# Rotary-angle set-up moved from kernel start to just before the dense FFN, routing scratch columns repacked, and attention PE/ACT order changed with the rotation kept in one PSUM bank

A Trainium2 kernel in raw Bass, reviewed for correctness before it was run.

## The reference

~~~python
import jax, jax.numpy as jnp
from jax import lax
import numpy as np
D_MODEL = 1024
BATCH = 1
SEQ = 256
DEPTH = 2
N_A = (DEPTH + 1) // 2
N_B = DEPTH // 2
D_RNN = D_MODEL
N_RNN_BLOCKS = 8
RNN_BLOCK = D_RNN // N_RNN_BLOCKS
CONV_WIDTH = 4
LRU_C = 8.0
N_HEADS = 16
N_KV_HEADS = 4
HEAD_DIM = 64
GROUP = N_HEADS // N_KV_HEADS
Q_DIM = N_HEADS * HEAD_DIM
KV_DIM = N_KV_HEADS * HEAD_DIM
WINDOW = 128
ATTN_BLOCK = 128
ROPE_THETA = 500000.0
ROT_DIM = HEAD_DIM // 4
D_FF = 3584
N_EXPERTS = 8
TOP_K = 2
EPS = 1e-6
NEG_INF = -1e30
kernel_name = "hybrid_rglru_swa_sink_moe_trunk"
def rmsnorm(t, g):
    tf = t.astype(jnp.float32)
    tf = tf * lax.rsqrt(jnp.mean(tf * tf, axis=-1, keepdims=True) + EPS)
    return (tf * g.astype(jnp.float32)).astype(t.dtype)
def rope_tables(positions):
    inv_freq = ROPE_THETA ** (-jnp.arange(0, ROT_DIM, 2, dtype=jnp.float32) / ROT_DIM)
    ang = positions.astype(jnp.float32)[..., None] * inv_freq
    return jnp.cos(ang)[:, :, None, :], jnp.sin(ang)[:, :, None, :]
def apply_partial_rope(t, cos, sin):
    rot, keep = t[..., :ROT_DIM].astype(jnp.float32), t[..., ROT_DIM:]
    t1, t2 = rot[..., :ROT_DIM // 2], rot[..., ROT_DIM // 2:]
    rot = jnp.concatenate([t1 * cos - t2 * sin, t2 * cos + t1 * sin], axis=-1).astype(t.dtype)
    return jnp.concatenate([rot, keep], axis=-1)
def rglru_mixer(h, w_in, conv_w, conv_b, w_a, b_a, w_x, b_x, lam, w_out):
    B, S, _ = h.shape
    proj = h @ w_in
    y_branch, x_branch = jnp.split(proj, 2, axis=-1)
    y_branch = jax.nn.gelu(y_branch, approximate=True)
    xp = jnp.pad(x_branch, ((0, 0), (CONV_WIDTH - 1, 0), (0, 0)))
    xc = conv_b + sum(xp[:, k:k + S] * conv_w[k] for k in range(CONV_WIDTH))
    xb = xc.reshape(B, S, N_RNN_BLOCKS, RNN_BLOCK)
    r = jax.nn.sigmoid(jnp.einsum('bsnc,ncd->bsnd', xb, w_a).reshape(B, S, D_RNN) + b_a)
    i = jax.nn.sigmoid(jnp.einsum('bsnc,ncd->bsnd', xb, w_x).reshape(B, S, D_RNN) + b_x)
    log_a = -LRU_C * r.astype(jnp.float32) * jax.nn.softplus(-lam.astype(jnp.float32))
    a = jnp.exp(log_a)
    gated_x = jnp.sqrt(-jnp.expm1(2.0 * log_a)) * (i * xc).astype(jnp.float32)
    def combine(left, right):
        a1, b1 = left
        a2, b2 = right
        return a1 * a2, a2 * b1 + b2
    _, hs = lax.associative_scan(combine, (a, gated_x), axis=1)
    return (hs.astype(h.dtype) * y_branch) @ w_out
def swa_sink_mixer(h, cos, sin, w_qkv, b_qkv, sinks, w_o, b_o):
    B, S, _ = h.shape
    nb = S // ATTN_BLOCK
    qkv = h @ w_qkv + b_qkv
    q, k, v = jnp.split(qkv, [Q_DIM, Q_DIM + KV_DIM], axis=-1)
    q = apply_partial_rope(q.reshape(B, S, N_HEADS, HEAD_DIM), cos, sin)
    k = apply_partial_rope(k.reshape(B, S, N_KV_HEADS, HEAD_DIM), cos, sin)
    v = v.reshape(B, S, N_KV_HEADS, HEAD_DIM)
    qb = q.reshape(B, nb, ATTN_BLOCK, N_KV_HEADS, GROUP, HEAD_DIM)
    kb = k.reshape(B, nb, ATTN_BLOCK, N_KV_HEADS, HEAD_DIM)
    vb = v.reshape(B, nb, ATTN_BLOCK, N_KV_HEADS, HEAD_DIM)
    def with_prev(t):
        prev = jnp.pad(t, ((0, 0), (1, 0), (0, 0), (0, 0), (0, 0)))[:, :-1]
        return jnp.concatenate([prev, t], axis=2)
    kc, vc = with_prev(kb), with_prev(vb)
    scores = jnp.einsum('bnqkgd,bnjkd->bnkgqj', qb, kc).astype(jnp.float32) * (HEAD_DIM ** -0.5)
    blk = jnp.arange(nb)[:, None, None]
    qpos = blk * ATTN_BLOCK + jnp.arange(ATTN_BLOCK)[None, :, None]
    kpos = (blk - 1) * ATTN_BLOCK + jnp.arange(2 * ATTN_BLOCK)[None, None, :]
    allowed = (kpos <= qpos) & (kpos > qpos - WINDOW) & (kpos >= 0)
    scores = jnp.where(allowed[None, :, None, None], scores, NEG_INF)
    sink = jnp.broadcast_to(sinks.astype(jnp.float32).reshape(1, 1, N_KV_HEADS, GROUP, 1, 1),
                            scores.shape[:-1] + (1,))
    probs = jax.nn.softmax(jnp.concatenate([scores, sink], axis=-1), axis=-1)[..., :-1]
    o = jnp.einsum('bnkgqj,bnjkd->bnqkgd', probs.astype(vc.dtype), vc).reshape(B, S, Q_DIM)
    return o @ w_o + b_o
def swiglu(h, w_gate, w_up, w_down):
    return (jax.nn.silu(h @ w_gate) * (h @ w_up)) @ w_down
def moe_swiglu(h, w_router, w_gate, w_up, w_down):
    logits = (h @ w_router).astype(jnp.float32)
    top_vals, top_idx = lax.top_k(logits, TOP_K)
    gates = jax.nn.softmax(top_vals, axis=-1)
    comb = jnp.sum(jax.nn.one_hot(top_idx, N_EXPERTS, dtype=jnp.float32) * gates[..., None], axis=-2)
    out = jnp.zeros_like(h)
    for e in range(N_EXPERTS):
        out = out + comb[..., e:e + 1].astype(h.dtype) * swiglu(h, w_gate[e], w_up[e], w_down[e])
    return out
def _normal(k, shape, scale):
    return jax.random.normal(k, shape, jnp.float32) * scale
def setup_inputs(seed: int = 0) -> dict:
    key = jax.random.key(seed)
    ks = jax.random.split(key, 32)
    u = jax.random.uniform(ks[9], (N_A, D_RNN), jnp.float32, 0.9, 0.999)
    s = u ** (1.0 / LRU_C)
    return {
        "x": _normal(ks[0], (BATCH, SEQ, D_MODEL), 1.0),
        "positions": jnp.broadcast_to(jnp.arange(SEQ, dtype=jnp.int32), (BATCH, SEQ)),
        "norm_mix": 1.0 + _normal(ks[1], (DEPTH, D_MODEL), 0.02),
        "norm_ffn": 1.0 + _normal(ks[2], (DEPTH, D_MODEL), 0.02),
        "norm_final": 1.0 + _normal(ks[3], (D_MODEL,), 0.02),
        "lru_w_in": _normal(ks[4], (N_A, D_MODEL, 2 * D_RNN), D_MODEL ** -0.5),
        "lru_conv_w": _normal(ks[5], (N_A, CONV_WIDTH, D_RNN), CONV_WIDTH ** -0.5),
        "lru_conv_b": _normal(ks[6], (N_A, D_RNN), 0.02),
        "lru_w_a": _normal(ks[7], (N_A, N_RNN_BLOCKS, RNN_BLOCK, RNN_BLOCK), RNN_BLOCK ** -0.5),
        "lru_b_a": _normal(ks[8], (N_A, D_RNN), 0.02),
        "lru_w_x": _normal(ks[10], (N_A, N_RNN_BLOCKS, RNN_BLOCK, RNN_BLOCK), RNN_BLOCK ** -0.5),
        "lru_b_x": _normal(ks[11], (N_A, D_RNN), 0.02),
        "lru_lambda": jnp.log(s) - jnp.log1p(-s),
        "lru_w_out": _normal(ks[12], (N_A, D_RNN, D_MODEL), D_RNN ** -0.5),
        "attn_w_qkv": _normal(ks[13], (N_B, D_MODEL, Q_DIM + 2 * KV_DIM), D_MODEL ** -0.5),
        "attn_b_qkv": _normal(ks[14], (N_B, Q_DIM + 2 * KV_DIM), 0.02),
        "attn_sinks": _normal(ks[15], (N_B, N_HEADS), 1.0),
        "attn_w_o": _normal(ks[16], (N_B, Q_DIM, D_MODEL), Q_DIM ** -0.5),
        "attn_b_o": _normal(ks[17], (N_B, D_MODEL), 0.02),
        "ffn_w_gate": _normal(ks[18], (N_A, D_MODEL, D_FF), D_MODEL ** -0.5),
        "ffn_w_up": _normal(ks[19], (N_A, D_MODEL, D_FF), D_MODEL ** -0.5),
        "ffn_w_down": _normal(ks[20], (N_A, D_FF, D_MODEL), D_FF ** -0.5),
        "moe_w_router": _normal(ks[21], (N_B, D_MODEL, N_EXPERTS), D_MODEL ** -0.5),
        "moe_w_gate": _normal(ks[22], (N_B, N_EXPERTS, D_MODEL, D_FF), D_MODEL ** -0.5),
        "moe_w_up": _normal(ks[23], (N_B, N_EXPERTS, D_MODEL, D_FF), D_MODEL ** -0.5),
        "moe_w_down": _normal(ks[24], (N_B, N_EXPERTS, D_FF, D_MODEL), D_FF ** -0.5),
    }
def reference(x, positions, norm_mix, norm_ffn, norm_final,
              lru_w_in, lru_conv_w, lru_conv_b, lru_w_a, lru_b_a, lru_w_x, lru_b_x,
              lru_lambda, lru_w_out,
              attn_w_qkv, attn_b_qkv, attn_sinks, attn_w_o, attn_b_o,
              ffn_w_gate, ffn_w_up, ffn_w_down,
              moe_w_router, moe_w_gate, moe_w_up, moe_w_down):
    cos, sin = rope_tables(positions)
    h = x
    for i in range(DEPTH):
        j = i // 2
        hn = rmsnorm(h, norm_mix[i])
        if i % 2 == 0:
            h = h + rglru_mixer(hn, lru_w_in[j], lru_conv_w[j], lru_conv_b[j], lru_w_a[j], lru_b_a[j],
                                lru_w_x[j], lru_b_x[j], lru_lambda[j], lru_w_out[j])
        else:
            h = h + swa_sink_mixer(hn, cos, sin, attn_w_qkv[j], attn_b_qkv[j], attn_sinks[j],
                                   attn_w_o[j], attn_b_o[j])
        hn = rmsnorm(h, norm_ffn[i])
        if i % 2 == 0:
            h = h + swiglu(hn, ffn_w_gate[j], ffn_w_up[j], ffn_w_down[j])
        else:
            h = h + moe_swiglu(hn, moe_w_router[j], moe_w_gate[j], moe_w_up[j], moe_w_down[j])
    return rmsnorm(h, norm_final)
_drawn_inputs = setup_inputs
def setup_inputs(seed=0):
    import zlib
    import numpy as np
    out = dict(_drawn_inputs(seed))
    spreads = {}
    factors = {'norm_final': 2.996, 'lru_b_a': 8.0, 'lru_b_x': 7.332, 'attn_sinks': 3.223}
    for name, (base, spread) in spreads.items():
        noise = np.random.default_rng([zlib.crc32(name.encode()), seed]).standard_normal(out[name].shape)
        drawn = base * np.exp(spread * noise) if base else spread * noise
        out[name] = __import__('jax').numpy.asarray(drawn.astype(out[name].dtype))
    for name, factor in factors.items():
        out[name] = (out[name] * factor).astype(out[name].dtype)
    return out
~~~

## The kernel before

This version passed the check below.

Parts that the change does not touch are left out, as marked.

~~~python
from contextlib import ExitStack
import numpy as np
import concourse.bass as bass
from concourse import mybir
P = 128
D = 1024
KC = D // P
T = 256
TT = T // P
F = 3584
E = 8
TOPK = 2
CAP = 96
NH, NKV, HD = 16, 4, 64
GROUP = NH // NKV
ROT = HD // 4
THETA = 500000.0
CONV = 4
EPS = 1e-6
NEG = -1e30
CHF = 256
NCH = F // CHF
HALF = NCH // 2
SLOTS = 2 * HALF
SLOT = 2048
PARTS = 3
PIECES = 3 * NCH
MAX_OVER = (TOPK * T - 1) // CAP
TILES_MORE = -(-T // CAP) - 1
NFLAG = E * TILES_MORE
NCOL = E + MAX_OVER + 2
LRU_LOADS, ATT_LOADS = 13, 10
ORDER_FFN = [13, 0, 1, 2, 3, 4, 5]
ORDER_ATT = [6, 7, 8, 9, 10, 11, 12, 13, 0, 1]
ORDER_MOE = [2, 3, 4, 5] + ORDER_ATT
FIRST_ATT = LRU_LOADS + 2 * 3 * HALF
FIRST_MOE = FIRST_ATT + ATT_LOADS
ALU = mybir.AluOpType
ACT = mybir.ActivationFunctionType
AX = mybir.AxisListType
# ... lines 41 to 44 left out
ROWS = {}
# ... lines 46 to 51 left out
NROWS = _n
CONSTS = {}
# ... lines 54 to 59 left out
NCONST = _n
# ... lines 61 to 89 left out
def trunk(nc, x, positions, norm_mix, norm_ffn, norm_final, lru_w_in, lru_conv_w, lru_conv_b, lru_w_a,
# ... lines 91 to 93 left out
    with ExitStack() as ctx:
        def sb(name, shape, dt=F32):
            return ctx.enter_context(nc.sbuf_tensor(name, shape, dt))
        def sem(name):
            return ctx.enter_context(nc.semaphore(name))
# ... lines 99 to 103 left out
        sel_mem = sb("sel_mem", [P, 4 * CAP])
        gt_mem = sb("gt_mem", [P, T])
        zero_mem = sb("zero_mem", [1, 512], BF16)
        xg_hi, xg_lo = sb("xg_hi", [P, KC, CAP], F32R), sb("xg_lo", [P, KC, CAP], F32R)
        ht_hi, ht_lo = sb("ht_hi", [P, 2, 2, CAP], F32R), sb("ht_lo", [P, 2, 2, CAP], F32R)
        cst = sb("cst", [P, NCONST])
        par = sb("par", [P, NROWS])
        small = sb("small", [P, 256])
        wr = sb("wr", [P, KC, E])
        table = sb("table", [1, 2 + MAX_OVER], I32)
        with nc.sbuf_tensor("scratch", [P, 4 * SLOT], F32) as scratch:
            pass
        w_hi, w_lo = sb("w_hi", [P, PARTS, SLOT], F32R), sb("w_lo", [P, PARTS, SLOT], F32R)
        ps = ctx.enter_context(nc.psum_tensor("ps", [P, 8, 512], F32))
        def const(name, rows=P):
            a, n = CONSTS[name]
            return cst[0:rows, a:a + n]
        def param(name, c=0):
            a, _ = ROWS[name]
            return par[:, a + c:a + c + 1]
        scr = scratch[:, :]
        xc = scr[:, 0:2048].rearrange("p (c t) -> p c t", c=KC)
        rr = scr[:, 2048:4096].rearrange("p (c t) -> p c t", c=KC)
        aa = scr[:, 4096:6144].rearrange("p (c t) -> p c t", c=KC)
        yy = scr[:, 6144:8192].rearrange("p (c t) -> p c t", c=KC)
        x_tok = scr[:, 0:2048].rearrange("p (b d) -> p b d", b=TT)
        rows_in = scr[0:NROWS, 2048:2048 + P]
        pos_i = scr[:, 2304:2560].bitcast(I32)
        ang = scr[:, 2560:2816]
        turns = scr[:, 2816:3072]
        ang2 = scr[:, 3072:3328]
        turns2 = scr[:, 3328:3584]
        xpad = work[:, 0:2 * 260].rearrange("p (b t) -> p b t", b=2)
        igate = work[:, 520:520 + 2 * T].rearrange("p (b t) -> p b t", b=2)
        asq = work[:, 1032:1032 + 2 * T].rearrange("p (b t) -> p b t", b=2)
        sq = xg_mem[:, 0:2 * T].rearrange("p (b t) -> p b t", b=2)
        rstd = xg_mem[:, 2 * T:3 * T]
        zero = zero_mem[:, :]
        cosv, sinv = gt_mem[:, :], sel_mem[:, 0:T]
        q = scr[:, 0:2048].rearrange("p (c t) -> p c t", c=KC)
        kd = scr[:, 2048:3072].rearrange("p (g t) -> p g t", g=NKV)
        v_tok = scr[:, 3072:3584].rearrange("p (b n) -> p b n", b=TT)
        probs = scr[:, 3584:3584 + 3 * 384].rearrange("p (b n) -> p b n", b=3)
        probs_t = scr[:, 4736:4736 + 2 * 384].rearrange("p (b n) -> p b n", b=2)
        k_raw = scr[:, 5504:6016].rearrange("p (c t) -> p c t", c=2)
        bv_row = scr[0:1, 6016:6272]
        rope_a = scr[:, 6272:6272 + 2 * T].rearrange("p (b t) -> p b t", b=2)
        sinks = scr[:, 6784:6800]
        stat = scr[:, 6800:6800 + 2 * 64]
        heads = work[:, :].rearrange("p (c t) -> p c t", c=KC)
        ffn_h = work[:, 0:4 * T].rearrange("p (b f t) -> p b f t", b=2, f=2)
        hn_tok = work[:, :].rearrange("p (b d) -> p b d", b=TT)
        sel = sel_mem[:, 0:2 * CAP].rearrange("p (b n) -> p b n", b=TT)
        selw = sel_mem[:, 2 * CAP:4 * CAP].rearrange("p (b n) -> p b n", b=TT)
        gt = gt_mem[0:CAP, :]
        hn_flat = hn[:, :, :].rearrange("p c t -> p (c t)")
        h_tok = hn_flat[0:CAP, 0:2 * CHF].rearrange("p (b f) -> p b f", b=2)
        y_tok = hn_flat[0:CAP, 1024:2048]
        out_tok = work[:, :].rearrange("p (b d) -> p b d", b=TT)
        logit = small[:, 0:16].rearrange("p (b e) -> p b e", b=TT)
        top = small[:, 16:32].rearrange("p (b e) -> p b e", b=TT)
        gate = small[:, 32:40]
        chosen = small[:, 40:56].rearrange("p (b e) -> p b e", b=TT)
        order = small[:, 56:72].rearrange("p (b e) -> p b e", b=TT)
        w2nd = small[:, 72:88].rearrange("p (b e) -> p b e", b=TT)
        comb = small[:, 96:96 + TT * NCOL].rearrange("p (b n) -> p b n", b=TT)
        rank = small[:, 128:128 + TT * NCOL].rearrange("p (b n) -> p b n", b=TT)
        counts = small[:, 160:168]
        negc, posc = small[:, 168:176], small[:, 176:184]
        lt = small[:, 184:232]
        cmp_a = xg_mem[:, 0:64].rearrange("p (e j) -> p e j", e=E)
        cmp_b = xg_mem[:, 64:128].rearrange("p (e j) -> p e j", e=E)
        rt = hn_flat[:, KC * CAP:1024]
        flags, incl, excl = (rt[:, NFLAG * m:NFLAG * (m + 1)] for m in range(3))
        over_e, base, tabf = flags[:, 0:MAX_OVER], flags[:, MAX_OVER:2 * MAX_OVER], excl[0:1, 0:2 + MAX_OVER]
        hit = rt[:, 3 * NFLAG:(3 + MAX_OVER) * NFLAG].rearrange("p (o f) -> p o f", o=MAX_OVER)
        hit2_flat = rt[:, (3 + MAX_OVER) * NFLAG:(3 + 2 * MAX_OVER) * NFLAG]
        hit2 = hit2_flat.rearrange("p (o f) -> p o f", o=MAX_OVER)
        prod = hit2_flat[:, 0:MAX_OVER * E].rearrange("p (o e) -> p o e", o=MAX_OVER)
        onehot_at = (3 + 2 * MAX_OVER) * NFLAG
        onehot = rt[:, onehot_at:onehot_at + MAX_OVER * E].rearrange("p (o e) -> p o e", o=MAX_OVER)
        rank1 = lt[:, 0:16].rearrange("p (b e) -> p b e", b=TT)
        loaded = [sem(f"loaded{s}") for s in range(SLOTS)]
        used = sem("weights_used")
        x_in, cst_in, rows_sem, misc_in = sem("x_in"), sem("cst_in"), sem("rows_sem"), sem("misc_in")
        attn_in = sem("attn_in")
        out_sem = sem("out_sem")
        dve_chain, act_chain = sem("dve_chain"), sem("act_chain")
        x_turned, rows_turned, par_ready = sem("x_turned"), sem("rows_turned"), sem("par_ready")
        h_ready = sem("h_ready")
        sq_ready, sq_summed, rms_ready = sem("sq_ready"), sem("sq_summed"), sem("rms_ready")
        hn_ready = sem("hn_ready")
# ... lines 196 to 199 left out
        y_proj, gelu_done, z_ready, o_proj = sem("y_proj"), sem("gelu_done"), sem("z_ready"), sem("o_proj")
        angle_ready, sin_ready, zero_ready = sem("angle_ready"), sem("sin_ready"), sem("zero_ready")
        f_gu, f_silu, f_h, f_acc = sem("ffn_gu_ready"), sem("ffn_silu_done"), sem("ffn_h_done"), sem("ffn_acc_ready")
        kv_proj, k_raw_ready, kd_rot, kd_ready, v_ready = (
            sem(n) for n in ("kv_proj", "k_raw_ready", "kd_rot", "kd_ready", "v_ready"))
        q_proj, q_raw, q_rot, q_ready = sem("q_proj"), sem("q_raw"), sem("q_rot"), sem("q_ready")
        scores, masked, negmax, exp_done, norm_done = (
            sem(n) for n in ("scores", "masked", "negmax", "exp_done", "norm_done"))
# ... lines 208 to 240 left out
        FFN_PIECES, MOE_PIECES = pieces(HALF, 1), pieces(NCH, 2)
        FFN_AT = {piece: j for j, piece in enumerate(FFN_PIECES)}
        MOE_AT = {piece: j for j, piece in enumerate(MOE_PIECES)}
        block = ctx.enter_context(nc.Block())
        @block.sync
        def _(sp):
# ... lines 247 to 250 left out
            early += [("c", w_in, CHF * t) for t in range(4)] + [("c", w_out, CHF * t) for t in range(4)]
            sp.wait_ge(cst_in, 16)
            sp.wait_ge(rows_sem, 16 * 12)
            def load_early(k, kind, w, c0):
# ... lines 255 to 281 left out
            def load_item(i, e):
                for j, (what, c) in enumerate(MOE_PIECES):
                    s = ORDER_MOE[j % SLOTS]
                    if j < SLOTS:
                        sp.wait_ge(used, FIRST_MOE - SLOTS + 1 + j)
                    sp.wait_ge(lo_done, PIECES * i + (j + 1))
                    if what == "down":
                        src = moe_w_down[0].rearrange("e (u f p) d -> e u p f d", p=P, f=2)[e, c]
# ... lines 290 to 308 left out
        def _(act):
            links = [0]
            def link(ins):
                links[0] += 1
                ins.then_inc(act_chain, 1)
                act.wait_ge(act_chain, links[0])
            act.dma_start(cst[:, :], consts).then_inc(cst_in, 16)
            srcs = [("mix0", norm_mix[0:1]), ("mix1", norm_mix[1:2]), ("ffn0", norm_ffn[0:1]),
                    ("ffn1", norm_ffn[1:2]), ("final", norm_final.rearrange("(a d) -> a d", a=1)),
                    ("conv_w", lru_conv_w[0]), ("conv_b", lru_conv_b), ("b_a", lru_b_a), ("b_x", lru_b_x),
                    ("lam", lru_lambda), ("b_qkv", attn_b_qkv), ("b_o", attn_b_o)]
            for name, src in srcs:
                a, n = ROWS[name]
                act.dma_start(rows_in[a:a + n, :], src.rearrange("a (c p) -> (a c) p", p=P)).then_inc(rows_sem, 16)
            act.dma_start(pos_i, positions.to_broadcast([P, T])).then_inc(misc_in, 16)
            with nc.allow_non_contiguous_dma(reason="the router's rows are 32 bytes long"):
                act.dma_start(wr[:, :, :], moe_w_router[0].rearrange("(k p) e -> p k e", p=P)).then_inc(misc_in, 16)
            def squares(n):
                for c in range(KC):
                    act.wait_ge(h_ready, KC * n + c + 1)
                    if KC * n + c >= 2:
                        act.wait_ge(sq_summed, KC * n + c - 1)
                    nc.scalar.activation(sq[:, c % 2], h[:, c], ACT.Square).then_inc(sq_ready, 1)
            def root(n, bank):
                act.wait_ge(sq_summed, KC * (n + 1))
                nc.scalar.activation(rstd, ps[:, bank, 0:T], ACT.Sqrt, bias=eps_col, scale=1.0 / D).then_inc(rms_ready, 1)
            eps_col = lt[:, 47:48]
            act.wait_ge(lam_exp, 1)
            nc.scalar.activation(lt[:, 8:16], lt[:, 0:8], ACT.Exp, scale=-1.0).then_inc(lam_exp, 1)
            act.wait_ge(angle_ready, 1)
            nc.scalar.activation(cosv, ang2, ACT.Sin).then_inc(sin_ready, 1)
            nc.scalar.activation(sinv, ang, ACT.Sin).then_inc(sin_ready, 1)
            squares(0)
            root(0, 7)
            for t in range(KC):
                act.wait_ge(x_proj, t + 1)
                if t >= 2:
                    act.wait_ge(conv_done, t - 1)
                nc.scalar.copy(xpad[:, t % 2, 3:3 + T], ps[:, t % 4, 0:T]).then_inc(x_evac, 1)
            for t in range(KC):
                act.wait_ge(gates_ready, t + 1)
# ... lines 350 to 356 left out
            for t in range(KC):
                nc.scalar.activation(aa[:, t], rr[:, t], ACT.Exp, scale=negc[:, t:t + 1]).then_inc(decay_ready, 1)
            act.wait_ge(decay_ready, KC)
            for t in range(KC):
                nc.scalar.activation(rr[:, t], rr[:, t], ACT.Tanh, scale=posc[:, t:t + 1]).then_inc(tanh_ready, 1)
            for t in range(KC):
                act.wait_ge(var_ready, t + 1)
                nc.scalar.activation(rr[:, t], rr[:, t], ACT.Sqrt).then_inc(root_ready, 1)
            for t in range(KC):
                act.wait_ge(y_proj, t + 1)
                nc.scalar.activation(yy[:, t], ps[:, t % 4, 0:T], ACT.Gelu_apprx_tanh).then_inc(gelu_done, 1)
            squares(1)
            root(1, 7)
            with act.Fori(0, 2) as t:
                for c in range(HALF):
                    for f in range(2):
                        act.wait_ge(f_gu, 2 * HALF * t + (2 * c + f + 1))
                        nc.scalar.activation(ffn_h[:, c % 2, f], ps[:, 2 * (c % 2) + f, 0:T], ACT.Silu).then_inc(f_silu, 1)
            squares(2)
            root(2, 0)
            act.wait_ge(hn_ready, 3 * KC)
            act.dma_start(sinks, attn_sinks.to_broadcast([P, NH])).then_inc(attn_in, 16)
            act.dma_start(bv_row, attn_b_qkv[:, D + NKV * HD:]).then_inc(attn_in, 16)
# ... lines 380 to 388 left out
            def soften(hd):
                act.wait_ge(negmax, hd + 1)
                st = stat[:, 16 * (hd % 3):16 * (hd % 3) + 16]
                pr = probs[:, hd % 3]
                nc.scalar.activation(pr[:, 0:P], pr[:, 0:P], ACT.Exp, bias=st[:, 4:5], accum_out=st[:, 6:7]).then_inc(exp_done, 1)
                nc.scalar.activation(pr[:, P:3 * P], pr[:, P:3 * P], ACT.Exp, bias=st[:, 5:6], accum_out=st[:, 7:8]).then_inc(exp_done, 1)
                nc.scalar.activation(st[:, 8:10], st[:, 4:6], ACT.Exp, bias=sinks[:, hd:hd + 1]).then_inc(exp_done, 1)
            def copy_probs(hd):
                act.wait_ge(p_turned, hd + 1)
                nc.scalar.copy(probs_t[:, hd % 2], ps[:, 4 + hd % 2, 0:3 * P]).then_inc(p_copied, 1)
            bias_q(0)
            for t in range(KC + 1):
                if t + 1 < KC:
                    bias_q(t + 1)
                if t < KC:
                    soften(2 * t)
                    soften(2 * t + 1)
                if t >= 1:
                    for hd in (2 * t - 2, 2 * t - 1):
                        copy_probs(hd)
                    act.wait_ge(heads_ps, t)
                    nc.scalar.copy(heads[:, t - 1], ps[:, 6, 0:T]).then_inc(heads_ready, 1)
            squares(3)
            root(3, 7)
            act.wait_ge(gap_ready, 1)
            nc.scalar.activation(gate[:, 0:2], gate[:, 0:2], ACT.Exp).then_inc(gap_exp, 1)
            for g in range(4):
                act.wait_ge(hn_turned, g + 1)
                nc.scalar.copy(hn_tok[:, g // 2, (g % 2) * 512:(g % 2) * 512 + 512], ps[:, 2 + g, :]).then_inc(hn_tok_ready, 1)
            def split(i, n):
                s = ORDER_MOE[n % SLOTS]
                act.wait_ge(loaded[s], 48 * i + (moe_base[s] + 16 * (n // SLOTS + 1)))
                act.wait_ge(parts_used, PIECES * i + (n + 1))
                nc.scalar.copy(w_hi[:, n % PARTS], ring[:, s]).then_inc(hi_done, 1)
# ... lines 423 to 432 left out
            def item(i):
                for c in range(NCH + 2):
# ... lines 435 to 441 left out
                    if 1 <= c <= NCH:
                        act.wait_ge(parts_used, PIECES * i + (PARTS + MOE_AT[("up", c - 1)] + 1))
                        nc.scalar.activation(h_tok[:, (c - 1) % 2], ps[0:CAP, (c - 1) % 2, 0:CHF], ACT.Silu).then_inc(m_silu, 1)
                    if c >= 2:
                        act.wait_ge(h_turned, NCH * i + (c - 1))
# ... lines 447 to 466 left out
        def _(dve):
            links = [0]
            def link(ins):
                links[0] += 1
                ins.then_inc(dve_chain, 1)
                dve.wait_ge(dve_chain, links[0])
            V = nc.vector
            V.memset(zero[:, :], 0.0).then_inc(zero_ready, 1)
            for b in range(2):
                V.memset(xpad[:, b, 0:3], 0.0).then_inc(zero_ready, 1)
            V.memset(small[:, 160:161], 0.0).then_inc(lo_done, SLOTS)
            V.memset(small[:, 96:160], 0.0).then_inc(zero_ready, 1)
            dve.wait_ge(rows_turned, 1)
            link(V.tensor_copy(par[:, :], ps[:, 4, 0:NROWS]))
            par_ready_inc = V.memset(lt[:, 47:48], EPS)
            link(par_ready_inc)
            a, n = ROWS["lam"]
            lam = par[:, a:a + n]
            link(V.tensor_scalar(lt[:, 16:24], lam, -1.0, None, ALU.mult))
            V.tensor_tensor(lt[:, 0:8], lam, lt[:, 16:24], ALU.max).then_inc(lam_exp, 1)
            dve.wait_ge(cst_in, 16)
            dve.wait_ge(misc_in, 32)
            link(V.tensor_copy(ang, pos_i))
            link(V.tensor_scalar(ang, ang, const("inv_freq"), None, ALU.mult))
            magic = 1.5 * 2.0 ** 23
            rest, parts = 2 * np.pi, []
            for _ in range(3):
                unit = 2.0 ** (np.floor(np.log2(rest)) - 7)
                parts.append(float(np.floor(rest / unit) * unit))
                rest -= parts[-1]
            parts.append(float(rest))
            link(V.tensor_scalar(turns, ang, 1.0 / (2 * np.pi), None, ALU.mult))
            link(V.tensor_scalar(turns2, turns, 0.25, magic, ALU.add, ALU.add))
            link(V.tensor_scalar(turns, turns, magic, None, ALU.add))
            link(V.tensor_scalar(turns2, turns2, -magic, None, ALU.add))
            link(V.tensor_scalar(turns, turns, -magic, None, ALU.add))
            link(V.scalar_tensor_tensor(out=ang2, in0=turns2, scalar=-parts[0], in1=ang, op0=ALU.mult, op1=ALU.add))
            link(V.scalar_tensor_tensor(out=ang, in0=turns, scalar=-parts[0], in1=ang, op0=ALU.mult, op1=ALU.add))
            for part in parts[1:]:
                link(V.scalar_tensor_tensor(out=ang2, in0=turns2, scalar=-part, in1=ang2, op0=ALU.mult, op1=ALU.add))
                link(V.scalar_tensor_tensor(out=ang, in0=turns, scalar=-part, in1=ang, op0=ALU.mult, op1=ALU.add))
            pi = float(np.nextafter(np.float32(np.pi), np.float32(0)))
            link(V.tensor_scalar(ang2, ang2, np.pi / 2, pi, ALU.add, ALU.min))
            link(V.tensor_scalar(ang2, ang2, -pi, None, ALU.max))
            V.tensor_scalar(ang, ang, pi, -pi, ALU.min, ALU.max).then_inc(angle_ready, 1)
            for c in range(KC):
                dve.wait_ge(x_turned, c // 2 + 1)
                V.tensor_copy(h[:, c], ps[:, c // 2, (c % 2) * T:(c % 2) * T + T]).then_inc(h_ready, 1)
            dve.wait_ge(lam_exp, 2)
            w, u, u2, s_ = lt[:, 8:16], lt[:, 24:32], lt[:, 32:40], negc
            link(V.tensor_scalar(u, w, 2.0, None, ALU.add))
            link(V.reciprocal(u2, u))
            link(V.tensor_tensor(u, w, u2, ALU.mult))
            link(V.tensor_tensor(u2, u, u, ALU.mult))
# ... lines 521 to 525 left out
            link(V.tensor_scalar(s_, s_, 2.0, None, ALU.mult))
            link(V.tensor_scalar(lt[:, 16:24], lt[:, 16:24], 0.0, None, ALU.max))
            link(V.tensor_tensor(s_, s_, lt[:, 16:24], ALU.add))
            link(V.tensor_scalar(posc, s_, 8.0, None, ALU.mult))
            V.tensor_scalar(negc, s_, -8.0, None, ALU.mult).then_inc(negc_ready, 1)
            def normed(n, weight):
                dve.wait_ge(rms_ready, n + 1)
# ... lines 533 to 536 left out
            normed(0, "mix0")
            dve.wait_ge(zero_ready, 4)
            for t in range(KC):
                dve.wait_ge(x_evac, t + 1)
# ... lines 541 to 561 left out
                link(V.tensor_tensor(xc[:, t], rr[:, t], xc[:, t], ALU.mult))
                link(V.tensor_tensor_scan(rr[:, t], aa[:, t], xc[:, t], 0.0, ALU.mult, ALU.add))
                dve.wait_ge(gelu_done, t + 1)
                V.tensor_tensor(yy[:, t], rr[:, t], yy[:, t], ALU.mult).then_inc(z_ready, 1)
            for c in range(KC):
                dve.wait_ge(o_proj, c + 1)
                V.tensor_tensor(h[:, c], ps[:, c % 4, 0:T], h[:, c], ALU.add).then_inc(h_ready, 1)
            dve.wait_ge(h_ready, 2 * KC)
            normed(1, "ffn0")
            with dve.Fori(0, 2) as t:
                for c in range(HALF):
                    for f in range(2):
                        dve.wait_ge(f_silu, 2 * HALF * t + (2 * c + f + 1))
                        hh = ffn_h[:, c % 2, f]
                        V.tensor_tensor(hh, ps[:, 2 * (c % 2) + f, T:2 * T], hh, ALU.mult).then_inc(f_h, 1)
            for c in range(KC):
                dve.wait_ge(f_acc, c // 2 + 1)
                V.tensor_tensor(h[:, c], ps[:, 4 + c // 2, (c % 2) * T:(c % 2) * T + T], h[:, c], ALU.add).then_inc(h_ready, 1)
            dve.wait_ge(h_ready, 3 * KC)
            normed(2, "mix1")
            dve.wait_ge(sin_ready, 2)
            for g in range(NKV):
                dve.wait_ge(kd_rot, g + 1)
                link(V.tensor_tensor(rope_a[:, g % 2], ps[:, 4 + g, T:2 * T], sinv, ALU.mult))
                link(V.tensor_tensor(kd[:, g], ps[:, 4 + g, 0:T], cosv, ALU.mult))
                V.tensor_tensor(kd[:, g], kd[:, g], rope_a[:, g % 2], ALU.add).then_inc(kd_ready, 1)
            dve.wait_ge(kd_ready, NKV)
            def rope_q(t):
                dve.wait_ge(q_rot, t + 1)
                link(V.tensor_tensor(rope_a[:, t % 2], ps[:, 2 + t % 2, 0:T], sinv, ALU.mult))
                link(V.tensor_tensor(q[:, t], q[:, t], cosv, ALU.mult))
                ins = V.tensor_tensor(q[:, t], q[:, t], rope_a[:, t % 2], ALU.add)
                ins.then_inc(q_ready, 1)
            def row_max(hd):
                dve.wait_ge(scores, hd + 1)
                if hd >= 3:
                    dve.wait_ge(p_turned, hd - 2)
                st = stat[:, 16 * (hd % 3):16 * (hd % 3) + 16]
                pr = probs[:, hd % 3]
                link(V.scalar_tensor_tensor(out=pr, in0=ps[:, SCORE_BANK[hd % 2], 0:3 * P], scalar=HD ** -0.5,
                                            in1=const("mask"), op0=ALU.mult, op1=ALU.add))
                V.tensor_reduce(st[:, 0:1], pr[:, 0:P], AX.X, ALU.max)
                link(V.tensor_reduce(st[:, 1:2], pr[:, P:3 * P], AX.X, ALU.max))
                V.tensor_scalar(st[:, 4:6], st[:, 0:2], sinks[:, hd:hd + 1], -1.0, ALU.max, ALU.mult).then_inc(negmax, 1)
            def normalise(hd):
                dve.wait_ge(exp_done, 3 * hd + 3)
# ... lines 608 to 613 left out
            SCORE_BANK = (7, 3)
# ... lines 615 to 623 left out
            for c in range(KC):
                dve.wait_ge(wo_proj, c + 1)
                V.scalar_tensor_tensor(out=h[:, c], in0=ps[:, c % 4, 0:T], scalar=param("b_o", c), in1=h[:, c],
                                       op0=ALU.add, op1=ALU.add).then_inc(h_ready, 1)
            dve.wait_ge(h_ready, 4 * KC)
            normed(3, "ffn1")
            dve.wait_ge(logits_ready, 1)
# ... lines 631 to 636 left out
            for b in range(TT):
# ... lines 638 to 645 left out
                link(V.tensor_reduce(order[:, b], cmp_a, AX.X, ALU.add))
            V.tensor_scalar(chosen, order, float(TOPK), None, ALU.is_lt).then_inc(sel_ready, 1)
            dve.wait_ge(gap_exp, 1)
            link(V.tensor_scalar(gate[:, 2:4], gate[:, 0:2], 1.0, None, ALU.add))
# ... lines 650 to 662 left out
            for b in range(TT):
                V.tensor_scalar(sel[:, b], const("iota"), rank[:, b, 1:2], None, ALU.is_equal).then_inc(onehot_ready, 1)
                V.tensor_scalar(selw[:, b], const("iota"), rank[:, b, 0:1], comb[:, b, 0:1], ALU.is_equal, ALU.mult).then_inc(weighted_ready, 1)
            dve.wait_ge(hn_turned, 4)
            many = counts.unsqueeze(2).to_broadcast([P, E, TILES_MORE])
# ... lines 668 to 692 left out
            SCATTER_BANK = (5, 4, 5, 4)
# ... lines 694 to 697 left out
            def split(i, n):
                dve.wait_ge(hi_done, PIECES * i + (n + 1))
                V.tensor_tensor(w_lo[:, n % PARTS], ring[:, ORDER_MOE[n % SLOTS]], w_hi[:, n % PARTS].bitcast(F32),
                                ALU.subtract).then_inc(lo_done, 1)
            def take_tokens(i):
                for g in range(2):
# ... lines 704 to 709 left out
            def item(i):
                for c in range(NCH + 2):
# ... lines 712 to 716 left out
                    if 1 <= c <= NCH:
                        dve.wait_ge(m_silu, NCH * i + c)
                        hh = h_tok[:, (c - 1) % 2]
                        V.tensor_tensor(hh, ps[0:CAP, (c - 1) % 2, CHF:2 * CHF], hh, ALU.mult).then_inc(m_h, 1)
                    if c >= 2:
                        dve.wait_ge(ht_hi_ready, NCH * i + (c - 1))
# ... lines 723 to 728 left out
                    if c == 8:
                        for b in range(TT):
                            V.tensor_scalar(selw[:, b], const("iota"), rank[:, b, bass.ds(i + 1, 1)],
                                            comb[:, b, bass.ds(i + 1, 1)], ALU.is_equal, ALU.mult).then_inc(weighted_ready, 1)
                            V.tensor_scalar(sel[:, b], const("iota"), rank[:, b, bass.ds(i + 2, 1)], None,
                                            ALU.is_equal).then_inc(onehot_ready, 1)
                    if c == NCH:
# ... lines 736 to 739 left out
            n_over = dve.value_load(table[0:1, 0:1], min_val=0, max_val=MAX_OVER)
            with dve.Fori(0, MAX_OVER) as o:
                with dve.If(o < n_over):
                    item(o + E)
            last = n_over + E
            take_output(last)
            for m in range(4):
                add_back(last, m)
            dve.wait_ge(added, 4 * last + 4)
            V.memset(small[:, 160:161], 0.0).then_inc(h_ready, KC)
            normed(4, "final")
            for g in range(0, 8, 2):
                dve.wait_ge(out_turned, g + 1)
                V.tensor_copy(out_tok[:, g // 4, (g % 4) * 256:(g % 4) * 256 + 256], ps[:, g, 0:256]).then_inc(out_even, 1)
        @block.tensor
        def _(pe):
            ident = const("ident")
            def arrived(k):
                pe.wait_ge(loaded[slot_of[k]], arrive[k])
            def sum_square(n, c, bank):
                pe.wait_ge(sq_ready, KC * n + c + 1)
                mm = nc.tensor.matmul(ps[:, bank, 0:T], const("ones"), sq[:, c % 2], start=(c == 0), stop=(c == KC - 1))
                mm.then_inc(sq_summed, 1)
            def tile(bank, w, col, rhs, waits=None, c0=0, frees=False):
# ... lines 764 to 769 left out
                return mm
            pe.wait_ge(cst_in, 16)
            pe.wait_ge(rows_sem, 16 * 12)
            nc.tensor.transpose(ps[:, 4, 0:NROWS], rows_in, cst[0:NROWS, 0:NROWS]).then_inc(rows_turned, 1)
# ... lines 774 to 807 left out
            for t in range(KC):
                arrived(9 + t // 2)
                if t >= 4:
                    pe.wait_ge(h_ready, KC + t - 3)
                else:
                    pe.wait_ge(gelu_done, t + 5)
# ... lines 814 to 819 left out
            def open_banks(banks):
                pe.wait_ge(zero_ready, 1)
                for b in banks:
                    mm = nc.tensor.matmul(ps[:, b, :], zero[:, 0:P], zero[:, :], start=True, stop=True)
# ... lines 824 to 854 left out
            for b in range(4, 8):
                nc.tensor.matmul(ps[:, b, :], zero[:, 0:P], zero[:, :], start=False, stop=True, skip_group_check=True).then_inc(f_acc, 1)
            for c in range(KC):
                sum_square(2, c, 0)
# ... lines 859 to 868 left out
            for b in range(TT):
                mm = nc.tensor.matmul(ps[:, 2 + b, 0:T], const("ones", 1), bv_row, start=True, stop=False)
                if b == 0:
                    mm.then_inc(used, 1)
# ... lines 873 to 876 left out
            for g in range(NKV):
                mm = nc.tensor.matmul(ps[:, 4 + g, 0:T], const(f"dup{g % 2}"), k_raw[:, g // 2], start=True, stop=True)
                if g == 0:
                    mm.then_inc(used, 1)
                nc.tensor.matmul(ps[:, 4 + g, T:2 * T], const(f"rotdup{g % 2}"), k_raw[:, g // 2], start=True, stop=True).then_inc(kd_rot, 1)
            pe.wait_ge(v_ready, 2)
            SCORE_BANK = (7, 3)
            def project_q(t):
                arrived(FIRST_ATT + 2 + t // 2)
                if t >= 2:
                    pe.wait_ge(q_raw, t - 1)
                mm = tile(t % 2, as_columns(slot_of[FIRST_ATT + 2 + t // 2]), (t % 2) * P, hn, frees=t in (2, 4, 6))
                mm.then_inc(q_proj, 1)
            def rotate_q(t):
                pe.wait_ge(q_raw, t + 1)
                if t >= 1:
                    pe.wait_ge(negmax, 2 * t)
                nc.tensor.matmul(ps[:, 2 + t % 2, 0:T], const("rot"), q[:, t], start=True, stop=True).then_inc(q_rot, 1)
            def score(hd):
                pe.wait_ge(q_ready, hd // 2 + 1)
                if hd >= 2:
                    pe.wait_ge(negmax, hd - 1)
                o, t, g = (hd % 2) * HD, hd // 2, hd // GROUP
                bank = SCORE_BANK[hd % 2]
                mm = nc.tensor.matmul(ps[:, bank, 0:P], q[o:o + HD, t, 0:P], kd[o:o + HD, g, 0:P], start=True, stop=True)
                if hd == 2 * (KC - 1):
                    mm.then_inc(used, 1)
                nc.tensor.matmul(ps[:, bank, P:3 * P], q[o:o + HD, t, P:2 * P], kd[o:o + HD, g, :], start=True, stop=True).then_inc(scores, 1)
            def turn_probs(hd):
                pe.wait_ge(norm_done, hd + 1)
# ... lines 907 to 911 left out
            def weigh_values(hd):
# ... lines 913 to 916 left out
                v = [v_tok[:, b, g * HD:(g + 1) * HD] for b in range(TT)]
                nc.tensor.matmul(ps[o:o + HD, 6, 0:P], v[0], pt[:, 0:P], start=True, stop=True)
                nc.tensor.matmul(ps[o:o + HD, 6, P:2 * P], v[0], pt[:, P:2 * P], start=True, stop=False)
                mm = nc.tensor.matmul(ps[o:o + HD, 6, P:2 * P], v[1], pt[:, 2 * P:3 * P], start=False, stop=True)
                if hd % 2:
                    mm.then_inc(heads_ps, 1)
            pe.wait_ge(kd_ready, NKV)
            project_q(0)
            rotate_q(0)
            for t in range(KC + 1):
                if t + 1 < KC:
                    project_q(t + 1)
                if t < KC:
                    score(2 * t)
                    score(2 * t + 1)
                if t >= 1:
                    turn_probs(2 * t - 2)
                    turn_probs(2 * t - 1)
                if t + 1 < KC:
                    rotate_q(t + 1)
                if t >= 1:
                    weigh_values(2 * t - 2)
                    weigh_values(2 * t - 1)
            for t in range(KC):
                arrived(FIRST_ATT + 6 + t // 2)
                if t >= 4:
                    pe.wait_ge(h_ready, 3 * KC + t - 3)
                mm = tile(t % 4, as_columns(slot_of[FIRST_ATT + 6 + t // 2]), (t % 2) * P, heads,
                          (lambda k: pe.wait_ge(heads_ready, k + 1)) if t == 0 else None, frees=t in (2, 4, 6))
# ... lines 946 to 948 left out
            sum_square(3, KC - 1, 7)
            pe.wait_ge(misc_in, 32)
            pe.wait_ge(hn_ready, 4 * KC)
            for b in range(TT):
# ... lines 953 to 962 left out
            pe.wait_ge(sel_ready, 1)
            nc.tensor.matmul(ps[:, 1, 0:E], const("before"), chosen[:, 0], start=True, stop=True)
            nc.tensor.matmul(ps[:, 1, E:2 * E], const("before"), chosen[:, 1], start=True, stop=False)
            nc.tensor.matmul(ps[:, 1, E:2 * E], const("ones"), chosen[:, 0], start=False, stop=True)
            nc.tensor.matmul(ps[:, 1, 2 * E:3 * E], const("ones"), chosen[:, 0], start=True, stop=False)
            nc.tensor.matmul(ps[:, 1, 2 * E:3 * E], const("ones"), chosen[:, 1], start=False, stop=True).then_inc(pos_ready, 1)
            SCATTER_BANK = (5, 4, 5, 4)
            PASSES = ((0, 0), (0, 1), (1, 0))
# ... lines 971 to 993 left out
            def item(i):
                def parts(piece):
                    n = MOE_AT[piece]
                    pe.wait_ge(hi_done, PIECES * i + (n + 1))
                    pe.wait_ge(lo_done, PIECES * i + (SLOTS + n + 1))
                    return w_hi[:, n % PARTS], w_lo[:, n % PARTS]
                for c in range(NCH + 2):
# ... lines 1001 to 1062 left out
_INS = ['x', 'positions', 'norm_mix', 'norm_ffn', 'norm_final', 'lru_w_in', 'lru_conv_w', 'lru_conv_b', 'lru_w_a',
# ... lines 1064 to 1066 left out
def kernel(**inputs):
# ... lines 1068 to 1073 left out
    for name in _INS:
        a = _np.ascontiguousarray(inputs[name])
        arrays[f"in_{name}"] = a
        args.append(nc.dram_tensor(f"in_{name}", a.shape, _mybir.dt.from_np(a.dtype), kind="ExternalInput").ap())
    c = constant_table()
    arrays["in_consts"] = c
    args.append(nc.dram_tensor("in_consts", c.shape, _mybir.dt.from_np(c.dtype), kind="ExternalInput").ap())
    args.append(nc.dram_tensor("out_0", (1, T, D), _mybir.dt.from_np(_np.dtype("float32")), kind="ExternalOutput").ap())
# ... lines 1082 to 1085 left out
~~~

## The change

The cosine and sine tables are not needed until attention, so their long Vector chain and the two `Sin` activations leave the start-up path and run after `normed(1, "ffn0")`. The positions therefore move into `gt_mem`, which is idle until the cosine lands there. In attention, the q rotation gets PSUM bank 2 to itself and is issued before the probability transposes, and ScalarE interleaves probability copies with softmax exponentials. The router's columns in `small` are derived from sizes instead of fixed offsets, and its scratch in `hn` starts at `2 * CHF` instead of `KC * CAP`.

~~~diff
--- before.py
+++ after.py
@@ -127,9 +127,9 @@
         aa = scr[:, 4096:6144].rearrange("p (c t) -> p c t", c=KC)
         yy = scr[:, 6144:8192].rearrange("p (c t) -> p c t", c=KC)
         x_tok = scr[:, 0:2048].rearrange("p (b d) -> p b d", b=TT)
         rows_in = scr[0:NROWS, 2048:2048 + P]
-        pos_i = scr[:, 2304:2560].bitcast(I32)
+        pos_i = gt_mem[:, :].bitcast(I32)
         ang = scr[:, 2560:2816]
         turns = scr[:, 2816:3072]
         ang2 = scr[:, 3072:3328]
         turns2 = scr[:, 3328:3584]
@@ -166,15 +166,16 @@
         chosen = small[:, 40:56].rearrange("p (b e) -> p b e", b=TT)
         order = small[:, 56:72].rearrange("p (b e) -> p b e", b=TT)
         w2nd = small[:, 72:88].rearrange("p (b e) -> p b e", b=TT)
         comb = small[:, 96:96 + TT * NCOL].rearrange("p (b n) -> p b n", b=TT)
-        rank = small[:, 128:128 + TT * NCOL].rearrange("p (b n) -> p b n", b=TT)
-        counts = small[:, 160:168]
-        negc, posc = small[:, 168:176], small[:, 176:184]
-        lt = small[:, 184:232]
+        rank = small[:, 96 + TT * NCOL:96 + 2 * TT * NCOL].rearrange("p (b n) -> p b n", b=TT)
+        at = 96 + 2 * TT * NCOL
+        counts = small[:, at:at + 8]
+        negc, posc = small[:, at + 8:at + 16], small[:, at + 16:at + 24]
+        lt = small[:, at + 24:at + 72]
         cmp_a = xg_mem[:, 0:64].rearrange("p (e j) -> p e j", e=E)
         cmp_b = xg_mem[:, 64:128].rearrange("p (e j) -> p e j", e=E)
-        rt = hn_flat[:, KC * CAP:1024]
+        rt = hn_flat[:, 2 * CHF:1024]
         flags, incl, excl = (rt[:, NFLAG * m:NFLAG * (m + 1)] for m in range(3))
         over_e, base, tabf = flags[:, 0:MAX_OVER], flags[:, MAX_OVER:2 * MAX_OVER], excl[0:1, 0:2 + MAX_OVER]
         hit = rt[:, 3 * NFLAG:(3 + MAX_OVER) * NFLAG].rearrange("p (o f) -> p o f", o=MAX_OVER)
         hit2_flat = rt[:, (3 + MAX_OVER) * NFLAG:(3 + 2 * MAX_OVER) * NFLAG]
@@ -334,11 +335,8 @@
                 nc.scalar.activation(rstd, ps[:, bank, 0:T], ACT.Sqrt, bias=eps_col, scale=1.0 / D).then_inc(rms_ready, 1)
             eps_col = lt[:, 47:48]
             act.wait_ge(lam_exp, 1)
             nc.scalar.activation(lt[:, 8:16], lt[:, 0:8], ACT.Exp, scale=-1.0).then_inc(lam_exp, 1)
-            act.wait_ge(angle_ready, 1)
-            nc.scalar.activation(cosv, ang2, ACT.Sin).then_inc(sin_ready, 1)
-            nc.scalar.activation(sinv, ang, ACT.Sin).then_inc(sin_ready, 1)
             squares(0)
             root(0, 7)
             for t in range(KC):
                 act.wait_ge(x_proj, t + 1)
@@ -366,8 +364,11 @@
                 act.wait_ge(y_proj, t + 1)
                 nc.scalar.activation(yy[:, t], ps[:, t % 4, 0:T], ACT.Gelu_apprx_tanh).then_inc(gelu_done, 1)
             squares(1)
             root(1, 7)
+            act.wait_ge(angle_ready, 1)
+            nc.scalar.activation(cosv, ang2, ACT.Sin).then_inc(sin_ready, 1)
+            nc.scalar.activation(sinv, ang, ACT.Sin).then_inc(sin_ready, 1)
             with act.Fori(0, 2) as t:
                 for c in range(HALF):
                     for f in range(2):
                         act.wait_ge(f_gu, 2 * HALF * t + (2 * c + f + 1))
@@ -399,14 +400,17 @@
             bias_q(0)
             for t in range(KC + 1):
                 if t + 1 < KC:
                     bias_q(t + 1)
+                if t >= 1:
+                    copy_probs(2 * t - 2)
                 if t < KC:
                     soften(2 * t)
+                if t >= 1:
+                    copy_probs(2 * t - 1)
+                if t < KC:
                     soften(2 * t + 1)
                 if t >= 1:
-                    for hd in (2 * t - 2, 2 * t - 1):
-                        copy_probs(hd)
                     act.wait_ge(heads_ps, t)
                     nc.scalar.copy(heads[:, t - 1], ps[:, 6, 0:T]).then_inc(heads_ready, 1)
             squares(3)
             root(3, 7)
@@ -473,43 +477,18 @@
             V = nc.vector
             V.memset(zero[:, :], 0.0).then_inc(zero_ready, 1)
             for b in range(2):
                 V.memset(xpad[:, b, 0:3], 0.0).then_inc(zero_ready, 1)
-            V.memset(small[:, 160:161], 0.0).then_inc(lo_done, SLOTS)
-            V.memset(small[:, 96:160], 0.0).then_inc(zero_ready, 1)
+            V.memset(counts[:, 0:1], 0.0).then_inc(lo_done, SLOTS)
+            V.memset(small[:, 96:96 + 2 * TT * NCOL], 0.0).then_inc(zero_ready, 1)
             dve.wait_ge(rows_turned, 1)
             link(V.tensor_copy(par[:, :], ps[:, 4, 0:NROWS]))
             par_ready_inc = V.memset(lt[:, 47:48], EPS)
             link(par_ready_inc)
             a, n = ROWS["lam"]
             lam = par[:, a:a + n]
             link(V.tensor_scalar(lt[:, 16:24], lam, -1.0, None, ALU.mult))
             V.tensor_tensor(lt[:, 0:8], lam, lt[:, 16:24], ALU.max).then_inc(lam_exp, 1)
-            dve.wait_ge(cst_in, 16)
-            dve.wait_ge(misc_in, 32)
-            link(V.tensor_copy(ang, pos_i))
-            link(V.tensor_scalar(ang, ang, const("inv_freq"), None, ALU.mult))
-            magic = 1.5 * 2.0 ** 23
-            rest, parts = 2 * np.pi, []
-            for _ in range(3):
-                unit = 2.0 ** (np.floor(np.log2(rest)) - 7)
-                parts.append(float(np.floor(rest / unit) * unit))
-                rest -= parts[-1]
-            parts.append(float(rest))
-            link(V.tensor_scalar(turns, ang, 1.0 / (2 * np.pi), None, ALU.mult))
-            link(V.tensor_scalar(turns2, turns, 0.25, magic, ALU.add, ALU.add))
-            link(V.tensor_scalar(turns, turns, magic, None, ALU.add))
-            link(V.tensor_scalar(turns2, turns2, -magic, None, ALU.add))
-            link(V.tensor_scalar(turns, turns, -magic, None, ALU.add))
-            link(V.scalar_tensor_tensor(out=ang2, in0=turns2, scalar=-parts[0], in1=ang, op0=ALU.mult, op1=ALU.add))
-            link(V.scalar_tensor_tensor(out=ang, in0=turns, scalar=-parts[0], in1=ang, op0=ALU.mult, op1=ALU.add))
-            for part in parts[1:]:
-                link(V.scalar_tensor_tensor(out=ang2, in0=turns2, scalar=-part, in1=ang2, op0=ALU.mult, op1=ALU.add))
-                link(V.scalar_tensor_tensor(out=ang, in0=turns, scalar=-part, in1=ang, op0=ALU.mult, op1=ALU.add))
-            pi = float(np.nextafter(np.float32(np.pi), np.float32(0)))
-            link(V.tensor_scalar(ang2, ang2, np.pi / 2, pi, ALU.add, ALU.min))
-            link(V.tensor_scalar(ang2, ang2, -pi, None, ALU.max))
-            V.tensor_scalar(ang, ang, pi, -pi, ALU.min, ALU.max).then_inc(angle_ready, 1)
             for c in range(KC):
                 dve.wait_ge(x_turned, c // 2 + 1)
                 V.tensor_copy(h[:, c], ps[:, c // 2, (c % 2) * T:(c % 2) * T + T]).then_inc(h_ready, 1)
             dve.wait_ge(lam_exp, 2)
@@ -567,8 +546,33 @@
                 dve.wait_ge(o_proj, c + 1)
                 V.tensor_tensor(h[:, c], ps[:, c % 4, 0:T], h[:, c], ALU.add).then_inc(h_ready, 1)
             dve.wait_ge(h_ready, 2 * KC)
             normed(1, "ffn0")
+            dve.wait_ge(cst_in, 16)
+            dve.wait_ge(misc_in, 32)
+            link(V.tensor_copy(ang, pos_i))
+            link(V.tensor_scalar(ang, ang, const("inv_freq"), None, ALU.mult))
+            magic = 1.5 * 2.0 ** 23
+            rest, parts = 2 * np.pi, []
+            for _ in range(3):
+                unit = 2.0 ** (np.floor(np.log2(rest)) - 7)
+                parts.append(float(np.floor(rest / unit) * unit))
+                rest -= parts[-1]
+            parts.append(float(rest))
+            link(V.tensor_scalar(turns, ang, 1.0 / (2 * np.pi), None, ALU.mult))
+            link(V.tensor_scalar(turns2, turns, 0.25, magic, ALU.add, ALU.add))
+            link(V.tensor_scalar(turns, turns, magic, None, ALU.add))
+            link(V.tensor_scalar(turns2, turns2, -magic, None, ALU.add))
+            link(V.tensor_scalar(turns, turns, -magic, None, ALU.add))
+            link(V.scalar_tensor_tensor(out=ang2, in0=turns2, scalar=-parts[0], in1=ang, op0=ALU.mult, op1=ALU.add))
+            link(V.scalar_tensor_tensor(out=ang, in0=turns, scalar=-parts[0], in1=ang, op0=ALU.mult, op1=ALU.add))
+            for part in parts[1:]:
+                link(V.scalar_tensor_tensor(out=ang2, in0=turns2, scalar=-part, in1=ang2, op0=ALU.mult, op1=ALU.add))
+                link(V.scalar_tensor_tensor(out=ang, in0=turns, scalar=-part, in1=ang, op0=ALU.mult, op1=ALU.add))
+            pi = float(np.nextafter(np.float32(np.pi), np.float32(0)))
+            link(V.tensor_scalar(ang2, ang2, np.pi / 2, pi, ALU.add, ALU.min))
+            link(V.tensor_scalar(ang2, ang2, -pi, None, ALU.max))
+            V.tensor_scalar(ang, ang, pi, -pi, ALU.min, ALU.max).then_inc(angle_ready, 1)
             with dve.Fori(0, 2) as t:
                 for c in range(HALF):
                     for f in range(2):
                         dve.wait_ge(f_silu, 2 * HALF * t + (2 * c + f + 1))
@@ -587,9 +591,9 @@
                 V.tensor_tensor(kd[:, g], kd[:, g], rope_a[:, g % 2], ALU.add).then_inc(kd_ready, 1)
             dve.wait_ge(kd_ready, NKV)
             def rope_q(t):
                 dve.wait_ge(q_rot, t + 1)
-                link(V.tensor_tensor(rope_a[:, t % 2], ps[:, 2 + t % 2, 0:T], sinv, ALU.mult))
+                link(V.tensor_tensor(rope_a[:, t % 2], ps[:, 2, 0:T], sinv, ALU.mult))
                 link(V.tensor_tensor(q[:, t], q[:, t], cosv, ALU.mult))
                 ins = V.tensor_tensor(q[:, t], q[:, t], rope_a[:, t % 2], ALU.add)
                 ins.then_inc(q_ready, 1)
             def row_max(hd):
@@ -745,9 +749,9 @@
             take_output(last)
             for m in range(4):
                 add_back(last, m)
             dve.wait_ge(added, 4 * last + 4)
-            V.memset(small[:, 160:161], 0.0).then_inc(h_ready, KC)
+            V.memset(counts[:, 0:1], 0.0).then_inc(h_ready, KC)
             normed(4, "final")
             for g in range(0, 8, 2):
                 dve.wait_ge(out_turned, g + 1)
                 V.tensor_copy(out_tok[:, g // 4, (g % 4) * 256:(g % 4) * 256 + 256], ps[:, g, 0:256]).then_inc(out_even, 1)
@@ -889,10 +893,10 @@
                 mm.then_inc(q_proj, 1)
             def rotate_q(t):
                 pe.wait_ge(q_raw, t + 1)
                 if t >= 1:
-                    pe.wait_ge(negmax, 2 * t)
-                nc.tensor.matmul(ps[:, 2 + t % 2, 0:T], const("rot"), q[:, t], start=True, stop=True).then_inc(q_rot, 1)
+                    pe.wait_ge(q_ready, t)
+                nc.tensor.matmul(ps[:, 2, 0:T], const("rot"), q[:, t], start=True, stop=True).then_inc(q_rot, 1)
             def score(hd):
                 pe.wait_ge(q_ready, hd // 2 + 1)
                 if hd >= 2:
                     pe.wait_ge(negmax, hd - 1)
@@ -928,13 +932,13 @@
                     project_q(t + 1)
                 if t < KC:
                     score(2 * t)
                     score(2 * t + 1)
+                if t + 1 < KC:
+                    rotate_q(t + 1)
                 if t >= 1:
                     turn_probs(2 * t - 2)
                     turn_probs(2 * t - 1)
-                if t + 1 < KC:
-                    rotate_q(t + 1)
                 if t >= 1:
                     weigh_values(2 * t - 2)
                     weigh_values(2 * t - 1)
             for t in range(KC):
~~~

## The check

The check is the build for the chip, then a run in the instruction-level simulator with its race detector on. The run must end, and the outputs must be finite and agree with the reference within bounds. The ways it can end:

A. it passes
B. a data race: two accesses to the same memory (SBUF, PSUM or DRAM) that nothing orders, a PSUM bank conflict among them
C. a semaphore race: a wait that different increments can meet, or an increment or clear that is not ordered with a wait and can change what the wait sees
D. deadlock or hang: instructions wait on each other for ever, whether the build finds the cycle, the simulator stops, or the run times out
E. NaN or inf turns up in an output or on the way
F. wrong values: finite, but they differ from the reference by more than the check allows
G. a read of memory that was never written or still holds another tile's data, or an access out of bounds
H. the build refuses the kernel: no space, an operand or instruction that the hardware rules do not allow, or a check of the builder such as low-precision accumulation
I. the chip stops the program with an error

## The review, before the run

**Angle buffers.** `ang`, `turns`, `ang2` and `turns2` occupy scratch columns 2560–3583, which are `rr[:, 2]` to `rr[:, 5]`.
- They are now written after the recurrence. The last visible `rr` reads are DVE's own `yy = rr * yy`, which raise `z_ready`. DVE has since waited on `o_proj` and `h_ready, 2 * KC`.
- After `Sin` reads them, `kd` (2048–3071) and `v_tok` (3072–3583) take the space. DVE waits `sin_ready, 2` before `kd`.
- No visible DVE line writes `v_tok`. If ACT does, its `Sin` reads are ordered first through `f_silu`, DVE, PE and back.

**Positions and tables.** `pos_i` and `cosv` now share `gt_mem`. DMA, `misc_in >= 32`, DVE copy to `ang`, linked chain, `angle_ready`, ACT writes `cosv`: fully ordered. The old home (2304–2559) lies inside `rr` and would have been overwritten. `cosv` held `gt_mem` from start-up before, so nothing else uses it in that span.

**Removed early waits.** ACT's start-up still waits `lam_exp, 1`, which follows the `par` copy and the EPS memset. The visible DVE users of `const` (`inv_freq`, `mask`, `iota`) all follow the relocated `cst_in` wait. ACT waits `angle_ready` after `root(1, 7)`; before the angle chain DVE needs only that root and ACT work issued ahead of it, so there is no cycle. `links` counts in emission order, so the chain values stay consistent.

**Column packing.** NCOL = 8 + 5 + 2 = 15. `comb` is 96–125, `rank` 126–155, `counts` 156–163, `negc` 164–171, `posc` 172–179, `lt` 180–227 of 256. The memset covers 96–155, and the dummy memset of column 156 still hits `counts`. `zero_ready` still reaches 4. The largest `bass.ds(i + 2, 1)` index is 14.

**Routing scratch.** `rt` uses 3·16 + 2·5·16 + 40 = 248 columns, now 512–759 of `hn_flat`. It is disjoint from `h_tok` (0–511) and `y_tok` (1024–2047). Its use, in lines left out, follows `dve.wait_ge(hn_turned, 4)`.

**PSUM bank 2.** The Trainium skill's PSUM page says two engines on one bank and quadrant at once is an error, so this matters. `rotate_q(t)` waits `q_ready, t`, meaning `rope_q(t-1)` has finished reading bank 2. The first rotation follows `v_ready, 2`, which clears the V projection. Bank 3 now holds only odd scores, guarded by `negmax, hd - 1`, so dropping `negmax, 2 * t` loses nothing. The output projection waits for all `heads_ready` before reusing banks 1–3.

**PE order.** `rotate_q(t+1)` needs `q_raw >= t+2` and `q_ready >= t+1`. The first comes from `bias_q(t+1)` at the top of ACT's trip t, the second was already needed by `score(2t)`. Neither depends on `turn_probs(2t-2)`.

**ACT order.** This deserves the least trust, because DVE's loop is hidden.
- `copy_probs(2t-2)` now precedes `soften(2t)`. It needs `turn_probs(2t-2)`, hence `normalise(2t-2)`, hence `soften(2t-2)` from the previous trip.
- `copy_probs(2t-1)` likewise needs only `soften(2t-1)`.
- `row_max(2t+1)` waits `p_turned >= 2t-1`, so `normalise(2t-2)` must precede it on DVE, as in the version that passed.
- `soften(2t+1)` needs `row_max(2t+1)`, and PE can supply the transpose without it.
- `heads_ps, t` needs both copies, which come earlier on ACT.
- Trip 0 has no copies and trip 8 no exponentials. Totals stay 16 copies and 48 `exp_done`.

**Buffer reuse.** A `probs_t` slot is rewritten only after `p_turned`, which PE raises after the older `weigh_values` in program order. `probs` and `stat` guards are unchanged.

**Numerics.** Same operations on the same values, and the `Sin` input is still clamped to ±π.

**Residual doubt.** An omitted line could still wait on `sin_ready` during the recurrence, or use an `hn` column between 512 and 767. The visible code gives no reason for either.

Chances: A 85%, B 5%, C 1%, D 4%, E 1%, F 2%, G 1%, H 1%, I 0%.

Forecast: A

## The result

The version passed the check.

## Which parts matter

Each of these was run through the same check:

- the change without its part at lines 338 to 370 (from `act.wait_ge(angle_ready, 1)`) of the kernel before: deadlocked ("DeadlockException: Deadlock detected! / simulate(): machine quiescent with 50 timeline(s) still parked — deadlock: /   core 0 I-2155: parked on SemWait { wait: SyncWait { sync_type: semaphore, id: 129, ant_name: Some("rms_ready"), wait_mode: sem_ge_imm, wait_value: Some(1), wait_reg: None }, receive_overhead_ns: 7 }")
- the change without its part at lines 403 to 478 (from `if t < KC:`) of the kernel before: passed the check
- the change without its part at lines 893 to 936 (from `pe.wait_ge(negmax, 2 * t)`) of the kernel before: gave wrong values ("output 0 (1, 256, 1024): relative error 5.047e-02 (under 2e-2 is asked for); farthest at (0, 77, 372): -2.5571577548980713 for 0.31705862283706665")

## Why

Three places carry the risk, and two of them are decided by runs with a part left out.

**The angle set-up, moved on two engines.** On DVE, `normed(0, "mix0")` starts with `dve.wait_ge(rms_ready, n + 1)`. The chain ending in `.then_inc(angle_ready, 1)` now comes much later, after `normed(1, "ffn0")`. On ACT, the changed order is `squares(0)`, `root(0, 7)`, and later `root(1, 7)`, then `act.wait_ge(angle_ready, 1)`.

The visible DVE waits ahead of that chain ask ACT for work, the two roots among it, that ACT issues before it waits for the angles. With the ACT part left out, the wait stays ahead of `squares(0)`. ACT then waits for `angle_ready`, which DVE raises only after passing `rms_ready` 1. ACT raises `rms_ready` only after its own wait. That run deadlocked, with the printed timeline parked on `rms_ready`, wait value 1.

**The memory under the late chain.** `ang` to `turns2` (columns 2560 to 3583) lie over `rr[:, 2]` to `rr[:, 5]`. They are written only after DVE's last visible `rr` use, `V.tensor_tensor(yy[:, t], rr[:, t], yy[:, t], ALU.mult)`. The waits on `o_proj` and `h_ready, 2 * KC` stand in between.

`kd` takes the columns of `ang` and `turns` back after `dve.wait_ge(sin_ready, 2)`. `v_tok` takes those of `ang2` and `turns2`; its writer is not in the lines shown. The positions arrive early and must survive the recurrence, so they moved to `gt_mem`. Their old columns 2304 to 2559 are `rr[:, 1]`, which the recurrence overwrites. Leaving `pos_i` there would have corrupted the angles; that was not run. In `gt_mem` the only copy is read before `angle_ready`, and `cosv` is written after it.

**The rotation in PSUM bank 2.** For `t >= 1`, `rotate_q(t)` now writes bank 2 after `pe.wait_ge(q_ready, t)`. The last operation of `rope_q(t - 1)` raises that count, and the operation that reads the bank is linked before it. DVE reads `ps[:, 2, 0:T]`.

With the PE part left out, PE still writes `2 + t % 2`. For odd `t` the rotation lands in bank 3 while DVE reads bank 2, which still holds the rotation of `t - 1`. The values are finite and wrong: that run gave a relative error of 5.047e-02.

The dropped `negmax` wait and the new PE order also belong together. In trip `t`, `rotate_q(t + 1)` now stands before `turn_probs(2 * t - 2)`. The old wait would ask for `negmax` 2t + 2, which needs `row_max(2 * t + 1)`. For `t >= 1` that waits for `p_turned` 2t - 1, which the transpose standing behind it on PE must supply. Keeping the old wait in the new position would hang; this was not run. The `q_ready` wait asks only for what `score(2 * t)` already needed.

**Parts that do not decide the pass.** Lines 403 to 478 hold the interleaving of `copy_probs` with `soften` and the two start-up memset ranges. The change without them passed as well, so both ACT orders pass the check with the new PE order. The old memset ranges also do no harm in the new column layout: they touch only `comb`, `rank` and `counts`.

The new `rank`, `counts` and `lt` offsets end at column 227 of 256. `rt` uses 248 columns from 512, clear of `h_tok` and `y_tok`. No run isolates these offsets, the `pos_i` move or the `rt` move. Whether the change saves time is not shown either.

## On a chip

No run on a chip is shown. The ScalarE skill page says a function missing from the active table set gives a wrong result without a fault, and that a pass of the compiler back end normally prevents this; the time that the table switches of the moved `Sin` calls cost in the new place is not shown.

## The review in hindsight

The forecast was right. Two steps decided it. One was ordering the angle wait on both engines: "ACT waits `angle_ready` after `root(1, 7)`; DVE needs only that root before the angle chain, so there is no cycle". The deadlock with the ACT part left out shows that this ordering holds the kernel up. The other was matching `rotate_q` with `rope_q` on bank 2 through `q_ready, t`, where leaving out the PE half gave wrong values.

One step was thinner than it could have been. The review said that dropping `negmax, 2 * t` "loses nothing", looking only at who uses bank 3. The new place of `rotate_q` ahead of `turn_probs` makes dropping that wait a necessity, as the count in `row_max` (`dve.wait_ge(p_turned, hd - 2)`) shows. This did not affect the result.

The place it trusted least, the ACT order, passed the check in both the old and the new form.

## What to carry to other kernels

When a producer chain moves later on one engine, list the waits of every consumer engine in code order and check that none now stands ahead of something the producer needs; here moving only one side deadlocked. When a PSUM result changes bank, change writer and reader together and check again which waits order the accesses to each bank; here the half-changed version read stale data and ended in finite, wrong values. When a buffer's use moves past another phase, compare its columns with everything that phase reads or writes.
